# A change to a kernel

A Trainium2 kernel in raw Bass. Each change is traced through the code before it is run; then its result is given, and at the end why.

## The inputs

From the reference program:

~~~python
D_MODEL = 1024
BATCH = 1
SEQ = 256
DEPTH = 2
N_EVEN = (DEPTH + 1) // 2
N_ODD = DEPTH // 2
MLA_HEADS = 8
MLA_Q_RANK = 384
MLA_KV_RANK = 256
MLA_NOPE = 64
MLA_ROPE = 32
MLA_V = 64
MLA_QK = MLA_NOPE + MLA_ROPE
Q_BLOCK = 128
RET_HEADS = 8
RET_DK = 64
RET_DV = 64
RET_CHUNK = 128
RET_DECAY_BASE = 5.0
GLA_HEADS = 4
GLA_DK = 128
GLA_DV = 256
GLA_GATE_RANK = 16
GLA_TAU = 16.0
GLA_CHUNK = 64
D_FF = 2816
CONV_W = 3
ROPE_THETA = 10000.0
EPS = 1e-6
EVEN_SPLIT = (MLA_Q_RANK, MLA_KV_RANK, MLA_ROPE,
              RET_HEADS * RET_DK, RET_HEADS * RET_DK, RET_HEADS * RET_DV, RET_HEADS * RET_DV)
EVEN_IN = MLA_Q_RANK + MLA_KV_RANK + MLA_ROPE + 2 * RET_HEADS * RET_DK + 2 * RET_HEADS * RET_DV
EVEN_OUT = MLA_HEADS * MLA_V + RET_HEADS * RET_DV
ODD_SPLIT = (GLA_HEADS * GLA_DK, GLA_HEADS * GLA_DK, GLA_HEADS * GLA_DV, GLA_HEADS * GLA_DV,
             GLA_GATE_RANK, GLA_GATE_RANK)
ODD_OUT = GLA_HEADS * GLA_DV
GRID_W = 64
CTX_LEN = 256
ATT_HEADS = 8
def setup_inputs(seed=0):
    out = dict(first_inputs(seed))
    for name, value in second_inputs(seed + 1).items():
        if name != "x":
            out[name + "_2"] = value
    return out
def setup_inputs(seed=0):
    import zlib
    import numpy as np
    out = dict(_drawn_inputs(seed))
    spreads = {}
    factors = {'mla_q_norm': 8.0,
     'mla_kv_norm': 8.0,
     'mla_q_head_norm': 8.0,
     'mla_k_head_norm': 8.0,
     'ret_out_norm': 4.107,
     'gla_b_gate_fwd': 3.365,
     'gla_b_gate_bwd': 3.527,
     'gla_out_norm': 3.943,
     'ffn_conv_b': 3.226,
     'norm1_g_2': 7.67,
     'norm2_g_2': 5.42,
     'conv_b_2': 64.0,
     'attn_sink_2': 8.0,
     'g_att_2': 8.0,
     'g_ml_2': 8.0,
     'b_router_2': 6.631,
     'final_g_2': 7.998}
    for name, (base, spread) in spreads.items():
        noise = np.random.default_rng([zlib.crc32(name.encode()), seed]).standard_normal(out[name].shape)
        drawn = base * np.exp(spread * noise) if base else spread * noise
        out[name] = jnp.asarray(drawn.astype(out[name].dtype))
    for name, factor in factors.items():
        out[name] = (out[name] * factor).astype(out[name].dtype)
    return out
~~~

## The kernel

This version passes the check below. Parts that the changes do not touch are left out, as marked.

~~~python
from collections import namedtuple
from contextlib import ExitStack
import numpy as np
import concourse.bass as bass
from concourse import mybir
from concourse.alu_op_type import AluOpType as ALU
ACT = mybir.ActivationFunctionType
AX = mybir.AxisListType
F32 = mybir.dt.float32
I32 = mybir.dt.int32
F32R = mybir.dt.float32r
P = 128
T = 256
TT = T // P
D = 1024
KD = D // P
F = 2816
KF = F // P
EPS = 1e-6
HUGE = 1e30
MH, MQK, MNOPE, MROPE, MV = 8, 96, 64, 32, 64
# ... lines 22 to 24 left out
RH, RD = 8, 64
GH, GK, GV, GC, GR, TAU = 4, 128, 256, 64, 16, 16.0
AH, AG, AD = 8, 2, 64
LH, LK, LV = 4, 64, 128
CAP = 15.0
NE = 8
# ... lines 31 to 35 left out
COLS = {}
NCOLS = 0
# ... lines 38 to 41 left out
    COLS[_name] = NCOLS
# ... lines 43 to 59 left out
NM = 256
# ... lines 61 to 65 left out
    tiles = [weights[p.name][p.at][p.row0:p.row1, p.col0:p.col1].reshape(-1, P, p.col1 - p.col0) for p in parts]
    return np.stack(tiles, 2).transpose(1, 0, 2, 3).reshape(-1)
def expert_pieces(x):
    up = [[Piece(w, (0, x), r * 512, (r + 1) * 512, j * NM, (j + 1) * NM) for w in ("exp_w1_2", "exp_w3_2")]
          for j in range(NP) for r in range(2)]
# ... lines 71 to 74 left out
MOD_PIECES = 48
# ... lines 76 to 81 stand in the diff
    p = np.arange(P)
# ... lines 83 to 122 left out
        self.engine, self.sig, self.order, self.steps, self.told = engine, sig, sig(name), 0, {}
    def step(self, ins):
        ins.then_inc(self.order, 1)
        self.steps += 1
        self.engine.wait_ge(self.order, self.steps)
    def tell(self, ins, name):
        ins.then_inc(self.sig(name), 1)
        self.told[name] = self.told.get(name, 0) + 1
        self.engine.wait_ge(self.sig(name), self.told[name])
    def wait(self, name, n):
        self.engine.wait_ge(self.sig(name), n)
def build(nc, A, out):
    ctx = ExitStack()
    with ctx:
        def sb(name, shape, dt=F32):
            return ctx.enter_context(nc.sbuf_tensor(name, shape, dt))
        sems = {}
        def sig(name):
            if name not in sems:
                sems[name] = ctx.enter_context(nc.semaphore(name))
            return sems[name]
# ... lines 144 to 148 left out
        res = sb("res", [P, 2, KD, T])
        h, h_lo = sb_twice("h", [P, 2, KD, T])
        extra = sb("extra", [P, 2 * KD * T], F32R)
        areaA, areaA_r = sb_twice("areaA", [P, 11280])
        areaB, areaB_r = sb_twice("areaB", [P, 8192])
        temp = sb("temp", [P, 1024])
        cst = sb("cst", [P, NKEEP])
        cols = sb("cols", [P, NCOLS])
        rows = sb("rows", [P, NROWS])
        mods = sb("mods", [P, 2, 48, 2])
        stat = sb("stat", [P, 96])
        passes = sb("passes", [P, 2], I32)
        ps = ctx.enter_context(nc.psum_tensor("ps", [P, 8, 512], F32))
        def keep(name, n):
            return cst[:, CST[name]:CST[name] + n]
# ... lines 164 to 169 stand in the diff
        def area(t, at, *dims):
# ... lines 171 to 224 left out
        g1 = [area(areaA_r, i * KF * T, KF, T) for i in range(2)]
        g2 = area(areaA, 0, KF, 2 * T)
        g2r = [area(areaB_r, 2048 + 4096 * i, 4, 2 * T) for i in range(2)]
# ... lines 228 to 237 left out
        sel8, before, slots, slot = (moe_const[:, a:b] for a, b in ((0, NE * P), (NE * P, NE * P + P),
                                                                    (NE * P + P, NE * P + 2 * P),
                                                                    (NE * P + 2 * P, NE * P + 2 * P + 2)))
# ... lines 241 to 259 left out
        first_split = {}
        block = ctx.enter_context(nc.Block())
        STILES = {0: [2, 3, 0, 1], 1: [2, 3]}
# ... lines 263 to 275 left out
        def _(pe):
            def take(*key, bank=None):
                if bank is None:
                    bank = turn[0] % turn[1]
                    turn[0] += 1
                u = Use(bank, bank_uses[bank])
                bank_uses[bank] += 1
                assert key not in uses, key
                uses[key] = u
                if u.nth:
                    pe.wait_ge(bank_free[bank], u.nth)
                return u
            def full(ins, u):
                ins.then_inc(bank_full[u.bank], 1)
# ... lines 290 to 313 left out
            def mm(o, l, r, start=True, stop=True):
                return pe.matmul(o, l, r, start=start, stop=stop, skip_group_check=True)
            def mm3(o, left, right, start, stop):
# ... lines 317 to 332 stand in the diff
                h_tiles[:] = [h_tiles[1], h_tiles[1] + n * KD]
            def wait_h(hf, k):
                pe.wait_ge(sig("h_lo"), h_tiles[0] + hf * KD + k + 1)
            def project(tag, w, c0, c1, tiles, first=False):
                for j, a in enumerate(range(c0, c1, 512)):
                    b = min(a + 512, c1)
                    us = []
                    for half in range(2):
                        v = split_chunk(Piece(*w, half * 512, (half + 1) * 512, a, b), "p (k c) -> p k c", k=4)
                        for x, t in enumerate(tiles):
                            if half == 0:
                                us.append(take(tag, j, t))
                            for k in range(4):
                                kk = 4 * half + k
                                if first and j == 0:
                                    wait_h(t // 2, kk)
# ... lines 349 to 351 left out
                            if half == 1:
                                full(m, us[x])
# ... lines 354 to 360 stand in the diff
                    for m2 in range(2):
                        u = take(tag, 2 * c + m2)
                        for k in range(KD):
                            if c == 0 and m2 == 0 and k in (0, 4):
                                pe.wait_ge(sig("mixT_ready"), n - (k == 0))
                            m = mm3(ps[:, u.bank, 0:halves * T], lambda s: v[s][:, k, m2 * P:(m2 + 1) * P],
                                    lambda s: hs[s][:, 0:2, k, :] if halves > 1 else hs[s][:, 0, k, :],
# ... lines 368 to 373 stand in the diff
                    for g in range(2):
                        u = take(tag, "mixT", t, g)
                        for j in range(4):
# ... lines 377 to 383 stand in the diff
                    src = [Piece(*w, 0, D, c0 + m0 * P, c0 + (m0 + 1) * P) for w, c0 in (wa, wb)]
# ... lines 385 to 396 stand in the diff
                        for a in range(2):
# ... lines 398 to 406 left out
                if halves == 2:
# ... lines 408 to 429 stand in the diff
                hidden[0] += KF
# ... lines 431 to 470 left out
            def turn_mod(i):
                pe.wait_ge(sig("mod_row"), i + 1)
                u = take("modT", i, bank=6)
                for m2 in range(2):
                    m = mm(ps[:, u.bank, 2 * m2:2 * m2 + 2], modrow[:, i % 2, m2 * P:(m2 + 1) * P], keep("modsel", 2))
                full(m, u)
            filled = [0]
            def fill(n):
                for i in range(filled[0], filled[0] + n):
                    l, c = divmod(i, MOD_PIECES // 2)
                    v = chunk(Piece("w_mod_2", l, 0, D, c * 256, (c + 1) * 256), SLOT, "p (k c) -> p k c", k=8)
                    u = take("mod", i, bank=7)
                    for half in range(2):
                        for strip in range(4):
                            k = 2 * strip + half
                            m = mm(ps[32 * strip:32 * strip + 32, u.bank, 0:256], cond32[:, k, :], v[:, k, :],
                                   half == 0, half == 1)
                    full(m, u)
                    release_with(u)
                    if i:
                        turn_mod(i - 1)
# ... lines 492 to 498 stand in the diff
            fill(FILL["latents"])
# ... lines 500 to 548 left out
            for x in range(RH + 1):
# ... lines 550 to 556 left out
                if x >= 1:
# ... lines 558 to 567 left out
                    if y < RH - 1:
# ... lines 569 to 583 stand in the diff
# ... lines 584 to 614 left out
            for x in range(GH):
# ... lines 616 to 660 left out
# ... lines 661 to 672 stand in the diff
# ... lines 673 to 778 left out
# ... lines 779 to 790 stand in the diff
                us.append(u)
# ... lines 792 to 876 left out
            with pe.Fori(0, n_passes * (NE // 2)) as i:
                for e in range(2):
# ... lines 879 to 906 left out
                    for c in range(KF // 2):
                        v = expert_weights(i, e * CPE + KF + c, "p (k c) -> p k c", k=2)
                        for kk in range(2):
# ... lines 910 to 912 left out
                            for a in range(2):
                                m = mm3(ps[:, 2 + a, :], lambda s: hid[s][:, kt, :],
                                        lambda s: v[s][:, kk, a * 512:(a + 1) * 512], kt == 0, kt == KF - 1)
# ... lines 916 to 922 stand in the diff
            sp.dma_start(cols[:, :], A["cols"]).then_inc(sig("const_loaded"), 16)
            sp.dma_start(rows[:, :], A["rows"].partition_broadcast(P)).then_inc(sig("const_loaded"), 16)
            sp.dma_start(res[:, 0, :, :], A["xT"]).then_inc(sig("x_loaded"), 16)
            at = 0
            for n, (src, view, _, _) in enumerate(chunks):
                if n >= SLOTS:
                    sp.wait_ge(*chunks[n - SLOTS][2])
                end = at + P * size_of(src)
                sp.dma_start(view, A["stream"][at:end].rearrange("(p n) -> p n", p=P)).then_inc(slot_full[n % SLOTS], 16)
                at = end
            def load_expert(pair, n):
                e, c = divmod(n, CPE)
                slot = moe["plan"][n][0]
                sp.dma_start(ring[:, slot, :], A["experts"][pair * 2 + e, c, :, :]).then_inc(slot_full[slot], 16)
            for n in range(SLOTS):
                sp.wait_ge(*chunks[moe["chunk"] + n - SLOTS][2])
                load_expert(0, n)
            sp.wait_ge(sig("passes"), 1)
            last = sp.value_load(passes[0:1, 1:2], min_val=NE // 2 - 1, max_val=NE - 1)
            with sp.Fori(0, last) as i:
                for n in range(SLOTS, 2 * CPE + SLOTS):
                    sem, value, per = moe["plan"][n - SLOTS][2]
                    sp.wait_ge(sem, i * per + value)
                    sp.sem_inc(sig("slot_open"), 1)
                    load_expert((i + n // (2 * CPE)) % (NE // 2), n % (2 * CPE))
            for n in range(SLOTS, 2 * CPE):
                sem, value, per = moe["plan"][n - SLOTS][2]
# ... lines 950 to 955 stand in the diff
# ... lines 956 to 966 left out
            pool.dma_start(areaA[:, 5440:6464], C[:, CST["relp"]:CST["relp"] + 1024]).then_inc(sig("rel_loaded"), 16)
            pool.wait_ge(sig("residual"), 1)
# ... lines 969 to 976 left out
                pool.tensor_tensor(lo, src, hi.bitcast(F32), ALU.subtract).then_inc(sig("hidden_ready"), 1)
# ... lines 978 to 1003 left out
            pool.wait_ge(sig("residual"), 7)
# ... lines 1005 to 1007 left out
            with pool.Fori(0, n_passes * (NE // 2)) as i:
                for e in range(2):
                    for j in range(NP):
# ... lines 1011 to 1015 left out
# ... lines 1016 to 1024 stand in the diff
            return u
        def free(lane, ins, u, name=None):
            ins.then_inc(bank_free[u.bank], 1)
            lane.engine.wait_ge(bank_free[u.bank], u.nth + 1)
            if name:
                lane.engine.sem_inc(sig(name), 1)
# ... lines 1031 to 1054 left out
        def _(act):
# ... lines 1056 to 1069 stand in the diff
                    L.wait("att_m", ITEMS[at.tag] + n + 1)
# ... lines 1071 to 1090 left out
            def hi_upto(n):
                while his[0] < n:
                    weights_hi(his[0])
                    his[0] += 1
# ... lines 1095 to 1110 left out
            def turned_mod(i):
                l, c = divmod(i, MOD_PIECES // 2)
                u = look(act, "modT", i)
                free(L, copy(mods[:, l, 2 * c:2 * c + 2, :], ps[:, u.bank, 0:4].rearrange("p (a b) -> p a b", a=2)), u)
            def fill(n):
                for i in range(filled[0], filled[0] + n):
                    u = look(act, "mod", i)
                    free(L, copy(modrow[:, i % 2, :], ps[:, u.bank, 0:256]), u, "mod_row")
                    if i:
                        turned_mod(i - 1)
                filled[0] += n
# ... lines 1122 to 1130 left out
            L.tell(act.activation(cos, ang, ACT.Sin, scale=0.5), "sin_ready")
# ... lines 1132 to 1138 stand in the diff
            for t in range(TT):
                for i, (a, n) in enumerate(((0, CQ), (CQ, CKV))):
# ... lines 1141 to 1148 stand in the diff
                L.step(act.activation(r, r, ACT.Silu))
            act.sem_inc(sig("rg_ready"), 1)
# ... lines 1151 to 1155 left out
            for half in range(2):
                for t in range(TT):
                    u = look(act, "mla_kv", t, half)
# ... lines 1159 to 1168 stand in the diff
                    u = look(act, "mla", "qT", t, g)
# ... lines 1170 to 1177 left out
                                 ps[:, u.bank, :].rearrange("p (a b) -> p a b", a=4)), u, "ret_T")
# ... lines 1179 to 1210 stand in the diff
            for t in range(TT):
# ... lines 1212 to 1234 left out
            act.sem_inc(sig("gr_ready"), 1)
            for n in range(2 * GH):
                u = look(act, "gla_b", n)
                if n:
                    L.wait("gla_states", n)
# ... lines 1240 to 1259 stand in the diff
                    evacuate(L, copy, hi_upto, j + 2 * i, j + 11, tag, a, b, tiles, 0, dst, "proj_act")
# ... lines 1261 to 1291 left out
                for n, (sq, x, d) in enumerate(lsteps(l)):
# ... lines 1293 to 1297 left out
                    for i in range(ns - 2):
                        L.step(act.activation(lw[n % 2][:, i, :], ps[:, u.bank, 0:T], ACT.Exp,
# ... lines 1300 to 1318 stand in the diff
                        if m >= 2:
# ... lines 1320 to 1352 left out
            with act.Fori(0, n_passes * (NE // 2)) as i:
                expert_hi(i, 0)
                expert_hi(i, 1)
                for e in range(2):
                    for c in range(CPE):
# ... lines 1358 to 1369 left out
                        act.wait_ge(sig("moe_val"), i * (2 * NP) + (n + 1))
# ... lines 1371 to 1377 stand in the diff
            S, TTN, TS, STT = L.step, dve.tensor_tensor, dve.tensor_scalar, dve.scalar_tensor_tensor
            def copy(dst, src):
                return dve.tensor_copy(dst, src)
            def bc(v, axis, shape):
                return v.unsqueeze(axis).broadcast_to(shape)
# ... lines 1383 to 1404 stand in the diff
# ... lines 1405 to 1518 left out
            j = first_split["even_in"]
# ... lines 1520 to 1526 stand in the diff
                    ins = TS(v, v, stat[:, 2 * i + t:2 * i + t + 1], None, ALU.mult)
# ... lines 1528 to 1531 left out
            for t in range(TT):
# ... lines 1533 to 1541 left out
                dve.sem_inc(sig("mla_cT"), 1)
# ... lines 1543 to 1548 left out
            for i, v in enumerate(both):
                S(TTN(sq, v, v, ALU.mult))
# ... lines 1551 to 1557 stand in the diff
                S(TTN(v, v, bc(rows[:, ROWS[g]:ROWS[g] + MQK], 1, [P, 16, MQK]), ALU.mult))
# ... lines 1559 to 1562 left out
                dve.sem_inc(sig("mla_heads"), 1)
# ... lines 1564 to 1593 left out
            for t in range(TT):
# ... lines 1595 to 1597 left out
# ... lines 1598 to 1604 stand in the diff
# ... lines 1605 to 1609 left out
            def add_out(tag):
# ... lines 1611 to 1623 stand in the diff
                    if m >= 2:
                        L.wait("hidden_ready", KF * l + m - 1)
# ... lines 1626 to 1640 left out
# ... lines 1641 to 1647 stand in the diff
# ... lines 1648 to 1670 left out
            for x in range(GH):
                for d in range(2):
# ... lines 1673 to 1688 left out
                    dve.sem_inc(sig("gla_states"), 1)
# ... lines 1690 to 1699 left out
            for t in range(TT):
                v = po[:, t, 0:1024]
# ... lines 1702 to 1708 stand in the diff
# ... lines 1709 to 1712 left out
# ... lines 1713 to 1727 stand in the diff
# ... lines 1728 to 1861 left out
                for t in tiles:
                    for half, dst, nh in ((1, stat[:, 4 * t:4 * t + 4], 4), (0, stat[:, 16 + t:17 + t], 1)):
                        v = mix2[:, t, 512 * half:512 * half + 512]
# ... lines 1865 to 1871 stand in the diff
# ... lines 1872 to 1877 left out
                mixT(f"mix{l}", tiles, lambda f: col("g_att", 4 * l + f) if f < 4 else col("g_ml", 4 * l + f - 4))
                nh = 2 - l
                for m in range(KD):
                    lo_upto(first_split[f"out{l}"] + min(m // 2 + 3, 4))
                    u = look(dve, f"out{l}", m)
                    for hf in range(nh):
# ... lines 1884 to 1886 left out
                        if hf < nh - 1:
# ... lines 1888 to 1893 stand in the diff
                norm(nh, lambda hf, k: gated(l, 4, hf, k), lambda hf, k: gated(l, 3, hf, k), split=l == 0)
                if l == 0:
# ... lines 1896 to 1904 left out
                    for hf in range(2):
                        for q in range(4):
                            u = look(dve, "ffn2", "down", hf, q)
                            for i in range(2):
# ... lines 1909 to 1912 left out
# ... lines 1913 to 1919 stand in the diff
# ... lines 1920 to 2014 left out
            for q in range(4):
                u = look(dve, "moe_acc", q)
                for i in range(2):
# ... lines 2018 to 2021 left out
# ... lines 2022 to 2028 stand in the diff
# ... lines 2029 to 2070 left out
~~~

## The check

Each version is built for the chip and then run in the instruction-level simulator with its race detector on. The run must end, and the outputs must be finite and agree with the reference within bounds. A version can fail by a data race, a semaphore race, a deadlock, NaN or inf, wrong values, a read of memory that it has not written, or a refusal by the build. The simulator fills memory that was never written with NaN and refuses most reads of bytes that still belong to an earlier tile. The race detector takes semaphore waits and drains, with what follows from them, as order. Queue order serves between TensorE's matmuls and transposes, except in the row-tile case below; on another engine it does not order a compute instruction's write after an earlier compute instruction's read, whatever the distance. It also counts as data races, when nothing orders them, two engines on one PSUM bank and 32-partition quadrant, reads included; two matmuls from different row tiles of one tiling mode into one bank and quadrant; and two Pool instructions in which different Q7 cores both read or both write the same 16 partitions, the cores being counted from each operand's start partition. A wait on an engine's compute instruction covers its earlier compute instructions. Most reads of SBUF or PSUM bytes last written under another tensor's name are refused, padding included.

## Change 1, to the kernel above

~~~diff
--- before.py
+++ after.py
@@ -76,6 +76,10 @@
 FILL = {"start": 3, "latents": 2, "heads": 7, "attention": 16, "ret_rope": 3, "even_mix": 2, "ffn0": 1, "odd": 1,
         "gla_gates": 2, "gla": 8, "odd_mix": 2, "ffn1": 1}
 assert sum(FILL.values()) == MOD_PIECES
+ONE = [(0, q) for q in range(4)]
+NORM = {"even": ONE, "ffn0": ONE, "odd": ONE, "ffn1": ONE, "n1_0": [(1, q) for q in range(4)] + ONE,
+        "n2_0": [(hf, q) for q in range(4) for hf in range(2)], "n1_1": ONE + [(1, q) for q in range(4)],
+        "n2_1": ONE, "final": ONE}
 MIXED = {"even": 0, "odd": 2, "mix0": 4, "mix1": 8}
 def constants():
     c = np.zeros((P, NCST), np.float32)
@@ -164,6 +168,8 @@
         def col(name, i):
             return cols[:, COLS[name] + i:COLS[name] + i + 1]
         ident, ones = keep("ident", P), keep("ones", P)
+        rstds = areaA[:, 10368:10880]
+        warm = sb("warm", [P, 1])
         eps = keep("eps", 1)
         hflat = h[:, :, :, :].rearrange("p a k t -> p (a k t)")
         spare = h[:, 1, :, :].rearrange("p k t -> p (k t)")
@@ -317,16 +323,22 @@
                 mm(o, left(0), right(0), start, False)
                 mm(o, left(0), right(1), False, False)
                 return mm(o, left(1), right(0), False, stop)
-            def sum_squares(tag, halves):
-                pe.wait_ge(sig("squares_ready"), norm_count[0] + 1)
-                norm_count[0] += 1
-                u = take("norm", tag, bank=4 if tag == "final" else None)
-                n = len(halves)
-                for k in range(KD):
-                    m = mm(ps[:, u.bank, 0:n * T], ones, h[:, 0:n, k, :] if n > 1 else h[:, 0, k, :],
-                           k == 0, k == KD - 1)
-                full(m, u)
-            norm_count = [0]
+            squared = [0]
+            def sum_squares(tag, a=0, b=None):
+                steps = NORM[tag]
+                for i in range(a, len(steps) if b is None else b):
+                    if i == 0:
+                        sum_squares.u = take("norm", tag, bank={"final": 4, "n1_0": 0}.get(tag))
+                    u, hf = sum_squares.u, steps[i][0]
+                    squared[0] += 1
+                    pe.wait_ge(sig("square"), squared[0])
+                    for kk in range(2):
+                        m = mm(ps[:, u.bank, hf * T:(hf + 1) * T], ones, temp[:, (2 * (i % 2) + kk) * T:(2 * (i % 2) + kk + 1) * T],
+                               i == 0 and kk == 0, kk == 1 and hf not in [x[0] for x in steps[i + 1:]])
+                    if i < len(steps) - 1:
+                        m.then_inc(sig("square_used"), 1)
+                    else:
+                        full(m, u)
             hs = (h_hi, h_lo)
             h_tiles = [0, 0]
             def h_split(n):
@@ -354,7 +366,7 @@
                         if half == 0:
                             release(m)
                     release_with(us[-1])
-            def out_project(tag, w, halves, n):
+            def out_project(tag, w, halves, n, norm):
                 first_split[tag] = len(splits)
                 for c in range(4):
                     v = split_chunk(Piece(*w, 0, D, c * 256, (c + 1) * 256), "p (k c) -> p k c", k=8)
@@ -368,6 +380,8 @@
                                     k == 0, k == KD - 1)
                         full(m, u)
                     release_with(u)
+                    if c in (1, 2):
+                        sum_squares(norm, (c - 1) * halves, c * halves)
             def transpose_mix(tag, src, tiles):
                 for t in tiles:
                     pe.wait_ge(sig("mix_ready"), MIXED[tag] + t + 1)
@@ -377,7 +391,7 @@
                             f = 4 * g + j
                             m = pe.transpose(ps[:, u.bank, j * P:(j + 1) * P], src[:, t, f * P:(f + 1) * P], ident)
                         full(m, u)
-            def ffn(tag, wa, wb, wd, halves, first_bank):
+            def ffn(tag, wa, wb, wd, halves, early=lambda: None):
                 first_split[tag] = len(splits)
                 h_split(halves)
                 for m0 in range(KF):
@@ -385,12 +399,12 @@
                     v = split_chunk(src, "p (k a c) -> p k a c", k=8, a=2)
                     if halves == 1:
                         u = take(tag, "up", m0, bank=m0 % 4)
-                        for a in range(2):
-                            for k in range(KD):
-                                if m0 == 0 and a == 0:
-                                    wait_h(0, k)
+                        for k in range(KD):
+                            if m0 == 0:
+                                wait_h(0, k)
+                            for a in range(2):
                                 m = mm3(ps[:, u.bank, a * T:(a + 1) * T], lambda s: v[s][:, k, a, :],
-                                        lambda s: hs[s][:, 0, k, :], k == 0, k == KD - 1)
+                                        lambda s: hs[s][:, 0, k, :], k == 0 and a == 0, k == KD - 1)
                         full(m, u)
                         release_with(u)
                     else:
@@ -408,22 +422,27 @@
                     ffn2_down.append(len(chunks))
                 for c in range(KF // 2):
                     v = split_chunk(Piece(*wd, c * 256, (c + 1) * 256, 0, D), "p (k c) -> p k c", k=2)
-                    for kk in range(2):
+                    tail = c == KF // 2 - 1
+                    if tail:
+                        early()
+                    every = [(hf, m0) for hf in range(halves) for m0 in range(KD)]
+                    order = [(kk, x) for x in every for kk in range(2)] if tail else [(kk, x) for kk in range(2) for x in every]
+                    pe.wait_ge(sig("hidden_ready"), hidden[0] + 2 * c + (2 if tail else 1))
+                    for n, (kk, (hf, m0)) in enumerate(order):
                         kt = 2 * c + kk
-                        pe.wait_ge(sig("hidden_ready"), hidden[0] + kt + 1)
-                        for hf in range(halves):
-                            for m0 in range(KD):
-                                if (hf, m0 // 2) not in us:
-                                    us[hf, m0 // 2] = take(tag, "down", hf, m0 // 2, bank=(4 + m0 // 2 + 4 * hf) % 8)
-                                u = us[hf, m0 // 2]
-                                m = mm3(ps[:, u.bank, (m0 % 2) * T:(m0 % 2 + 1) * T],
-                                        lambda s: v[s][:, kk, m0 * P:(m0 + 1) * P],
-                                        lambda s: (g1[s][:, kt, :] if halves == 1
-                                                   else g2r[s][:, kt % 4, hf * T:(hf + 1) * T]),
-                                        kt == 0 and m0 % 2 == 0, kt == KF - 1)
-                                if kt == KF - 1 and m0 % 2 == 1:
-                                    full(m, u)
-                    if c < KF // 2 - 1:
+                        if not tail and n == len(every):
+                            pe.wait_ge(sig("hidden_ready"), hidden[0] + kt + 1)
+                        if (hf, m0 // 2) not in us:
+                            us[hf, m0 // 2] = take(tag, "down", hf, m0 // 2, bank=(4 + m0 // 2 + 4 * hf) % 8)
+                        u = us[hf, m0 // 2]
+                        m = mm3(ps[:, u.bank, (m0 % 2) * T:(m0 % 2 + 1) * T],
+                                lambda s: v[s][:, kk, m0 * P:(m0 + 1) * P],
+                                lambda s: (g1[s][:, kt, :] if halves == 1
+                                           else g2r[s][:, kt % 4, hf * T:(hf + 1) * T]),
+                                kt == 0 and m0 % 2 == 0, kt == KF - 1)
+                        if kt == KF - 1 and m0 % 2 == 1:
+                            full(m, u)
+                    if not tail:
                         release(m)
                     else:
                         release_with(u)
@@ -492,7 +511,7 @@
                 filled[0] += n
             pe.wait_ge(sig("cond_ready"), 1)
             fill(FILL["start"])
-            sum_squares("even", [0])
+            sum_squares("even")
             first_split["even_in"] = len(splits)
             h_split(1)
             project("even_in", ("w_in_even", 0), 0, EVEN["end"], range(TT), True)
@@ -569,15 +588,20 @@
                         m.then_inc(sig("ret_pv"), 1)
             fill(FILL["even_mix"])
             transpose_mix("even", mix0, range(TT))
-            out_project("even_out", ("w_out_even", 0), 1, 2 * (MIXED["even"] + TT))
+            out_project("even_out", ("w_out_even", 0), 1, 2 * (MIXED["even"] + TT), "ffn0")
             def first_ffn(l):
+                sum_squares(f"ffn{l}", 2)
                 fill(FILL[f"ffn{l}"])
-                sum_squares(f"ffn{l}", [0])
+                if l == 1:
+                    turn_mod(MOD_PIECES - 1)
                 up = ("ffn_w_up", l)
-                ffn(f"ffn{l}", (up, 0), (up, F), ("ffn_w_down", l), 1, 4)
+                if l == 0:
+                    ffn("ffn0", (up, 0), (up, F), ("ffn_w_down", 0), 1)
+                else:
+                    ffn("ffn1", (up, 0), (up, F), ("ffn_w_down", 1), 1, lambda: sum_squares("n1_0", 0, 4))
             first_ffn(0)
+            sum_squares("odd")
             fill(FILL["odd"])
-            sum_squares("odd", [0])
             first_split["odd_in"] = len(splits)
             h_split(1)
             project("odd_in", ("w_in_odd", 0), 0, ODD["end"], range(TT), True)
@@ -661,12 +685,11 @@
                 full(m, u)
             fill(FILL["odd_mix"])
             transpose_mix("odd", po, range(TT))
-            out_project("odd_out", ("w_out_odd", 0), 1, 2 * (MIXED["odd"] + TT))
+            out_project("odd_out", ("w_out_odd", 0), 1, 2 * (MIXED["odd"] + TT), "ffn1")
             first_ffn(1)
-            turn_mod(MOD_PIECES - 1)
             turn[1] = 8
             for l in range(2):
-                sum_squares(f"n1_{l}", [0, 1])
+                sum_squares(f"n1_{l}", 4 if l == 0 else 0)
                 w = ("w_in_2", l)
                 xs, both = range(TT), range(4)
                 first_split[f"in{l}"] = len(splits)
@@ -779,12 +802,12 @@
                 turn[0] = 0
                 tiles = both if l == 0 else xs
                 transpose_mix(f"mix{l}", mix2, tiles)
-                out_project(f"out{l}", ("w_out_2", l), 2 if l == 0 else 1, 2 * (MIXED[f"mix{l}"] + len(tiles)))
-                sum_squares(f"n2_{l}", [0, 1] if l == 0 else [0])
+                out_project(f"out{l}", ("w_out_2", l), 2 if l == 0 else 1, 2 * (MIXED[f"mix{l}"] + len(tiles)), f"n2_{l}")
+                sum_squares(f"n2_{l}", 4 if l == 0 else 2)
                 if l == 1:
                     pe.wait_ge(sig("h_ready"), 8)
                 else:
-                    ffn("ffn2", (("ffn_w1_2", 0), 0), (("ffn_w3_2", 0), 0), ("ffn_w2_2", 0), 2, 4)
+                    ffn("ffn2", (("ffn_w1_2", 0), 0), (("ffn_w3_2", 0), 0), ("ffn_w2_2", 0), 2)
             us = []
             for t in range(TT):
                 u = take("router", t)
@@ -916,7 +939,7 @@
                         m.then_inc(sig("moe_down"), 1)
             pe.wait_ge(sig("yexp"), n_passes * NE + 1)
             scatter(n_passes * NE, True)
-            sum_squares("final", [0])
+            sum_squares("final")
         @block.sync
         def _(sp):
             sp.dma_start(cst[:, :], A["consts"][:, 0:NKEEP]).then_inc(sig("const_loaded"), 16)
@@ -950,6 +973,10 @@
                 sp.wait_ge(sem, last * per + value)
                 sp.sem_inc(sig("slot_open"), 1)
                 load_expert(NE // 2 - 1, n)
+            for i in range(4):
+                sp.wait_ge(sig("out_ready"), i + 1)
+                sp.dma_start(out[:, 2 * i:2 * i + 2, :], h[:, 0, 2 * i:2 * i + 2, :]).then_inc(sig("out_stored"), 16)
+            sp.wait_ge(sig("out_stored"), 64)
         @block.gpsimd
         def _(pool):
             C = A["consts"]
@@ -1016,9 +1043,6 @@
                         pool.wait_ge(sig("moe_hi"), i * (2 * NP) + (n + 1))
                         pool.tensor_tensor(lo, mturn[:, n % 2, :], hi.bitcast(F32),
                                            ALU.subtract).then_inc(sig("moe_hidden"), 1)
-            pool.wait_ge(sig("out_ready"), 1)
-            pool.dma_start(out, h[:, 0, :, :]).then_inc(sig("out_stored"), 16)
-            pool.wait_ge(sig("out_stored"), 16)
         def look(engine, *key):
             u = uses[key]
             engine.wait_ge(bank_full[u.bank], u.nth + 1)
@@ -1056,14 +1080,35 @@
             L = Lane(act, sig, "act_step")
             def copy(dst, src):
                 return act.activation(dst, src, ACT.Copy)
-            def rstd(dst, src, n):
-                L.step(act.activation(dst, src, ACT.Ln, bias=eps, scale=1.0 / n))
-            def norm(tag, n, before):
-                act.wait_ge(*before)
-                L.tell(act.activation(h[:, 0:n, :, :], res[:, 0:n, :, :], ACT.Square), "squares_ready")
-                u = look(act, "norm", tag)
-                free(L, act.activation(temp[:, 0:n * T], ps[:, u.bank, 0:n * T], ACT.Ln, bias=eps, scale=1.0 / D), u)
-                L.tell(act.activation(temp[:, 0:n * T], temp[:, 0:n * T], ACT.Exp, scale=-0.5), "rstd_ready")
+            added = [0]
+            def squares(tag, a=0, b=None):
+                steps = NORM[tag]
+                for i in range(a, len(steps) if b is None else b):
+                    hf, q = steps[i]
+                    if tag == "even":
+                        L.wait("x_loaded", 16)
+                    elif tag == "n1_0" and hf == 1:
+                        L.wait("ctx_loaded", 16)
+                    else:
+                        added[0] += 1
+                        L.wait("res_part", added[0])
+                    if i >= 2:
+                        L.wait("square_used", squares.before + i - 1)
+                    L.tell(act.activation(temp[:, 512 * (i % 2):512 * (i % 2) + 512],
+                                          res[:, hf, 2 * q:2 * q + 2, :].rearrange("p a b -> p (a b)"), ACT.Square),
+                           "square")
+                    if i == len(steps) - 1:
+                        squares.before += len(steps) - 1
+            squares.before = 0
+            def preload(function):
+                L.step(act.activation(warm[:, :], ones[:, 0:1], function))
+            def root(tag, a=0):
+                squares(tag, a)
+                u, n = look(act, "norm", tag), T * len({hf for hf, _ in NORM[tag]})
+                free(L, act.activation(rstds[:, 0:n], ps[:, u.bank, 0:n], ACT.Sqrt, bias=eps, scale=1.0 / D), u,
+                     "root_ready")
+            def rstd(v, n):
+                L.step(act.activation(v, v, ACT.Sqrt, bias=eps, scale=1.0 / n))
             def attend(at):
                 k0 = at.keys
                 for n, (t, hd) in enumerate(at.items):
@@ -1132,7 +1177,8 @@
             fill(FILL["start"])
             j = first_split["even_in"]
             hi_upto(j + 2)
-            norm("even", 1, (sig("x_loaded"), 16))
+            preload(ACT.Sqrt)
+            root("even")
             h_rounded(1)
             evacuate(L, copy, hi_upto, j, j + 12, "even_in", 0, EVEN["end"], range(TT), 0, lambda t, a, b: pe_[:, t, a:b], "proj_act")
             L.wait("proj_dve", PROJ["even_in"])
@@ -1141,8 +1187,8 @@
                     L.step(act.activation(spare[:, 0:n], pe_[:, t, a:a + n], ACT.Square,
                                           accum_out=stat[:, 2 * i + t:2 * i + t + 1]))
             for i, n in enumerate((CQ, CKV)):
-                rstd(stat[:, 2 * i:2 * i + 2], stat[:, 2 * i:2 * i + 2], n)
-            L.tell(act.activation(stat[:, 0:4], stat[:, 0:4], ACT.Exp, scale=-0.5), "mla_c_rstd")
+                rstd(stat[:, 2 * i:2 * i + 2], n)
+            act.sem_inc(sig("mla_c_rstd"), 1)
             fill(FILL["latents"])
             for t in range(TT):
                 r = pe_[:, t, EVEN["rg"]:EVEN["end"]]
@@ -1159,10 +1205,12 @@
                     dst = kv[:, t, 4 * half:4 * half + 4, :].rearrange("p a b -> p (a b)")
                     free(L, copy(dst, ps[:, u.bank, :]), u)
             act.sem_inc(sig("mla_qkv"), 1)
+            preload(ACT.Sqrt)
             fill(2)
             L.wait("mla_sumsq", 1)
-            rstd(stat[:, 0:32], stat[:, 0:32], MQK)
-            L.tell(act.activation(stat[:, 0:32], stat[:, 0:32], ACT.Exp, scale=-0.5), "mla_rstd")
+            rstd(stat[:, 0:32], MQK)
+            act.sem_inc(sig("mla_rstd"), 1)
+            preload(ACT.Exp)
             fill(FILL["heads"] - 2)
             for t in range(TT):
                 for g in range(2):
@@ -1179,32 +1227,44 @@
             for x in range(RH):
                 L.wait("ret_e", x + 1)
                 L.tell(act.activation(decay[:, x % 2, :, :], decay[:, x % 2, :, :], ACT.Exp), "ret_d")
+            preload(ACT.Sqrt)
             L.wait("ret_sumsq", 1)
-            rstd(stat[:, 0:16], stat[:, 0:16], RD)
-            L.tell(act.activation(stat[:, 0:16], stat[:, 0:16], ACT.Exp, scale=-0.5), "ret_rstd")
-            def project_out(tag, mix, tiles, gain):
+            rstd(stat[:, 0:16], RD)
+            act.sem_inc(sig("ret_rstd"), 1)
+            def project_out(tag, mix, tiles, gain, norm, n, after=None):
                 j = first_split[tag]
                 hi_upto(j + 2)
                 mixT_hi(mix, tiles, gain)
                 hi_upto(j + 4)
+                squares(norm, 0, n)
+                if after is not None:
+                    hi_upto(after + 1)
+                squares(norm, n, 2 * n)
+                if after is not None:
+                    hi_upto(after + 2)
+                root(norm, 2 * n)
             fill(FILL["even_mix"])
-            project_out("even_out", "even", range(TT), lambda f: col("ret_g", f - 4) if f >= 4 else None)
+            project_out("even_out", "even", range(TT), lambda f: col("ret_g", f - 4) if f >= 4 else None,
+                        "ffn0", 1, first_split["ffn0"])
             def ffn1(l):
                 fill(FILL[f"ffn{l}"])
                 j = first_split[f"ffn{l}"]
-                hi_upto(j + 2)
-                norm(f"ffn{l}", 1, (sig("residual"), 1 + 2 * l))
                 h_rounded(1)
+                if l == 1:
+                    turned_mod(MOD_PIECES - 1)
+                    act.sem_inc(sig("mod_done"), 1)
                 for m in range(CPE):
                     hi_upto(j + min(m + 3, CPE))
                     if m < KF:
                         L.wait("conv1", KF * l + m + 1)
                         L.tell(act.activation(fsil[:, m % 2, 0:T], fconv[:, m % 2, 0:T], ACT.Silu), "silu1")
+                    if m == KF:
+                        preload(ACT.Sqrt)
             ffn1(0)
-            fill(FILL["odd"])
             j = first_split["odd_in"]
             hi_upto(j + 2)
-            norm("odd", 1, (sig("residual"), 2))
+            root("odd")
+            fill(FILL["odd"])
             h_rounded(1)
             evacuate(L, copy, hi_upto, j, j + 14, "odd_in", 0, ODD["end"], range(TT), 0, lambda t, a, b: po[:, t, a:b], "proj_act")
             L.wait("proj_dve", PROJ["odd_in"])
@@ -1240,20 +1300,19 @@
                 L.step(act.activation(gex[:, 0:2, :], ps[:, u.bank, :].rearrange("p (a b) -> p a b", a=2), ACT.Exp))
                 free(L, act.activation(gex[:, 2, :], ps[:, u.bank, T:2 * T], ACT.Exp, scale=-1.0), u, "gla_ex")
                 fill(FILL["gla"] // (2 * GH))
+            preload(ACT.Sqrt)
             L.wait("gla_sumsq", 1)
-            rstd(stat[:, 0:8], stat[:, 0:8], GV)
-            L.tell(act.activation(stat[:, 0:8], stat[:, 0:8], ACT.Exp, scale=-0.5), "gla_rstd")
+            rstd(stat[:, 0:8], GV)
+            act.sem_inc(sig("gla_rstd"), 1)
             fill(FILL["odd_mix"])
-            project_out("odd_out", "odd", range(TT), lambda f: col("gla_g", f))
+            project_out("odd_out", "odd", range(TT), lambda f: col("gla_g", f), "ffn1", 1,
+                        first_split["ffn1"])
             ffn1(1)
-            turned_mod(MOD_PIECES - 1)
-            act.sem_inc(sig("mod_done"), 1)
+            squares("n1_0", 0, 4)
             for l in range(2):
-                if l == 0:
-                    L.wait("ctx_loaded", 16)
                 j = first_split[f"in{l}"]
                 hi_upto(j + 2)
-                norm(f"n1_{l}", 2, (sig("residual"), 4 + 2 * l))
+                root(f"n1_{l}", 4 if l == 0 else 0)
                 h_rounded(2)
                 before, after = in_stages(l)
                 for i, (tag, a, b, tiles, dst) in enumerate(before):
@@ -1300,19 +1359,20 @@
                                               bias=lc[:, STILES[sq][i], 0, d, x:x + 1], scale=-1.0))
                     act.sem_inc(bank_free[u.bank], 1)
                     act.sem_inc(sig("lexp"), 1)
+                preload(ACT.Sqrt)
                 L.wait("merge_sumsq", l + 1)
-                rstd(stat[:, 0:16], stat[:, 0:16], LV)
-                rstd(stat[:, 16:20], stat[:, 16:20], 512)
-                L.tell(act.activation(stat[:, 0:20], stat[:, 0:20], ACT.Exp, scale=-0.5), "merge_rstd")
+                rstd(stat[:, 0:16], LV)
+                rstd(stat[:, 16:20], 512)
+                act.sem_inc(sig("merge_rstd"), 1)
                 project_out(f"out{l}", f"mix{l}", range(4) if l == 0 else range(TT),
-                            lambda f: col("g_att", 4 * l + f) if f < 4 else col("g_ml", 4 * l + f - 4))
-                if l == 0:
-                    hi_upto(first_split["ffn2"] + 2)
-                norm(f"n2_{l}", 2 - l, (sig("residual"), 5 + 2 * l))
+                            lambda f: col("g_att", 4 * l + f) if f < 4 else col("g_ml", 4 * l + f - 4),
+                            f"n2_{l}", 2 - l, first_split["ffn2"] if l == 0 else None)
                 if l == 0:
                     h_rounded(2)
                     for m in range(CPE):
                         hi_upto(first_split["ffn2"] + min(m + 3, CPE))
+                        if m == KF:
+                            preload(ACT.Sqrt)
                         if m >= KF:
                             continue
                         u = look(act, "ffn2", "up", m, 0)
@@ -1371,7 +1431,8 @@
                         act.activation(msil[:, b, :], ps[:, b, 0:NM], ACT.Silu).then_inc(sig("moe_silu"), 1)
                         if c // 2:
                             turned(i, n - 1)
-            norm("final", 1, (sig("residual"), 8))
+            preload(ACT.Sqrt)
+            root("final")
         @block.vector
         def _(dve):
             L = Lane(dve, sig, "dve_step")
@@ -1383,22 +1444,30 @@
             norms = [0]
             def norm(n, gain, shift=None, name="h_ready", split=False):
                 norms[0] += 1
-                L.wait("rstd_ready", norms[0])
+                rs = rstds[:, 0:n * T]
+                L.wait("root_ready", norms[0])
+                S(dve.reciprocal(rs, rs))
                 for i in range(n * KD):
                     hf, k = divmod(i, KD)
                     if shift:
                         if k % 4 == 0:
                             S(TTN(h[:, hf, k:k + 4, :], res[:, hf, k:k + 4, :],
-                                  bc(temp[:, hf * T:(hf + 1) * T], 1, [P, 4, T]), ALU.mult))
+                                  bc(rs[:, hf * T:(hf + 1) * T], 1, [P, 4, T]), ALU.mult))
                         ins = TS(h[:, hf, k, :], h[:, hf, k, :], gain(hf, k), shift(hf, k), ALU.mult, ALU.add)
                     else:
                         ins = STT(out=h[:, hf, k, :], in0=res[:, hf, k, :], scalar=gain(hf, k),
-                                  in1=temp[:, hf * T:(hf + 1) * T], op0=ALU.mult, op1=ALU.mult)
+                                  in1=rs[:, hf * T:(hf + 1) * T], op0=ALU.mult, op1=ALU.mult)
                     if split:
                         L.tell(ins, "h_raw")
                     else:
                         S(ins)
-                dve.sem_inc(sig(name), 1)
+                    if name == "out_ready" and k % 2:
+                        dve.sem_inc(sig(name), 1)
+                if name != "out_ready":
+                    dve.sem_inc(sig(name), 1)
+            def inverted(name, n, v):
+                L.wait(name, n)
+                S(dve.reciprocal(v, v))
             def weights_lo(j):
                 s, n = splits[j] % SLOTS, size_of(chunks[splits[j]][0])
                 L.wait("weights_hi", j + 1)
@@ -1520,7 +1589,7 @@
             lo_upto(j + 2)
             norm(1, lambda hf, k: col("mix_even", k), split=True)
             evacuate(L, copy, lo_upto, j, j + 12, "even_in", 0, EVEN["end"], range(TT), 1, lambda t, a, b: pe_[:, t, a:b], "proj_dve")
-            L.wait("mla_c_rstd", 1)
+            inverted("mla_c_rstd", 1, stat[:, 0:4])
             for t in range(TT):
                 for i, (a, n) in enumerate(((0, CQ), (CQ, CKV))):
                     v = pe_[:, t, a:a + n]
@@ -1551,7 +1620,7 @@
                 ins = dve.tensor_reduce(stat[:, 16 * i:16 * i + 16], sq, AX.X, ALU.add)
                 S(ins)
             dve.sem_inc(sig("mla_sumsq"), 1)
-            L.wait("mla_rstd", 1)
+            inverted("mla_rstd", 1, stat[:, 0:32])
             t1, t2 = (area(spare, 1536 + 256 * i, TT, MH, 16) for i in range(2))
             for i, (v, v4, g) in enumerate(((both[0], qh, "qh"), (both[1], kx, "kh"))):
                 S(TTN(v, v, bc(stat[:, 16 * i:16 * i + 16], 2, [P, 16, MQK]), ALU.mult))
@@ -1598,7 +1667,7 @@
                 S(dve.tensor_reduce(stat[:, 8 * t:8 * t + 8], temp[:, 512:1024].rearrange("p (a b) -> p a b", a=8),
                                     AX.X, ALU.add))
             dve.sem_inc(sig("ret_sumsq"), 1)
-            L.wait("ret_rstd", 1)
+            inverted("ret_rstd", 1, stat[:, 0:16])
             L.wait("rg_ready", 1)
             for t in range(TT):
                 v = mix0[:, t, 512:1024]
@@ -1611,13 +1680,26 @@
                 for m in range(KD):
                     lo_upto(first_split[tag] + min(m // 2 + 3, 4))
                     u = look(dve, tag, m)
-                    free(L, TTN(res[:, 0, m, :], ps[:, u.bank, 0:T], res[:, 0, m, :], ALU.add), u)
+                    free(L, TTN(res[:, 0, m, :], ps[:, u.bank, 0:T], res[:, 0, m, :], ALU.add), u,
+                         "res_part" if m % 2 else None)
                 dve.sem_inc(sig("residual"), 1)
             add_out("even_out")
+            def modulations():
+                L.wait("mod_done", 1)
+                bm = cols[:, COLS["b_mod"]:COLS["b_mod"] + 96]
+                m = mods[:, :, :, :].rearrange("p l c x -> p (l c) x")
+                S(TTN(m, m, bc(bm, 2, [P, 96, 2]), ALU.add))
+                for l in range(2):
+                    for j, name in ((1, "norm1"), (4, "norm2")):
+                        g = cols[:, COLS[name] + 8 * l:COLS[name] + 8 * l + 8]
+                        m = mods[:, l, 8 * j:8 * j + 8, :]
+                        S(STT(out=m, in0=m, scalar=1.0, in1=bc(g, 2, [P, 8, 2]), op0=ALU.add, op1=ALU.mult))
             def ffn1(l):
                 j = first_split[f"ffn{l}"]
                 lo_upto(j + 2)
                 norm(1, lambda hf, k: col("ffn", 8 * l + k), split=True)
+                if l == 1:
+                    modulations()
                 def product(m):
                     u = uses[f"ffn{l}", "up", m]
                     L.wait("silu1", KF * l + m + 1)
@@ -1641,7 +1723,7 @@
                 for q in range(4):
                     u = look(dve, f"ffn{l}", "down", 0, q)
                     v = res[:, 0, 2 * q:2 * q + 2, :].rearrange("p a b -> p (a b)")
-                    free(L, TTN(v, ps[:, u.bank, :], v, ALU.add), u)
+                    free(L, TTN(v, ps[:, u.bank, :], v, ALU.add), u, "res_part")
                 dve.sem_inc(sig("residual"), 1)
             ffn1(0)
             j = first_split["odd_in"]
@@ -1702,7 +1784,7 @@
                 S(TTN(temp[:, :], v, v, ALU.mult))
                 S(dve.tensor_reduce(stat[:, 4 * t:4 * t + 4], temp[:, :].rearrange("p (a b) -> p a b", a=4), AX.X, ALU.add))
             dve.sem_inc(sig("gla_sumsq"), 1)
-            L.wait("gla_rstd", 1)
+            inverted("gla_rstd", 1, stat[:, 0:8])
             L.wait("gr_ready", 1)
             for t in range(TT):
                 v = po[:, t, 0:1024]
@@ -1713,15 +1795,6 @@
             mixT("odd", range(TT), lambda f: col("gla_g", f))
             add_out("odd_out")
             ffn1(1)
-            L.wait("mod_done", 1)
-            bm = cols[:, COLS["b_mod"]:COLS["b_mod"] + 96]
-            m = mods[:, :, :, :].rearrange("p l c x -> p (l c) x")
-            S(TTN(m, m, bc(bm, 2, [P, 96, 2]), ALU.add))
-            for l in range(2):
-                for j, name in ((1, "norm1"), (4, "norm2")):
-                    g = cols[:, COLS[name] + 8 * l:COLS[name] + 8 * l + 8]
-                    m = mods[:, l, 8 * j:8 * j + 8, :]
-                    S(STT(out=m, in0=m, scalar=1.0, in1=bc(g, 2, [P, 8, 2]), op0=ALU.add, op1=ALU.mult))
             def gated(l, j, hf, m):
                 return mods[:, l, 8 * j + m, hf:hf + 1]
             for l in range(2):
@@ -1865,7 +1938,7 @@
                         S(TTN(temp[:, 512:1024], v, v, ALU.mult))
                         S(dve.tensor_reduce(dst, temp[:, 512:1024].rearrange("p (a b) -> p a b", a=nh), AX.X, ALU.add))
                 dve.sem_inc(sig("merge_sumsq"), 1)
-                L.wait("merge_rstd", l + 1)
+                inverted("merge_rstd", l + 1, stat[:, 0:20])
                 L.wait("o_ready", l + 1)
                 for t in tiles:
                     v = mix2[:, t, 512:1024]
@@ -1888,6 +1961,8 @@
                             S(ins)
                         else:
                             free(L, ins, u)
+                        if m % 2:
+                            dve.sem_inc(sig("res_part"), 1)
                 dve.sem_inc(sig("residual"), 1)
                 if l == 0:
                     lo_upto(first_split["ffn2"] + 2)
@@ -1913,7 +1988,7 @@
                                 if i == 0:
                                     S(ins)
                                 else:
-                                    free(L, ins, u)
+                                    free(L, ins, u, "res_part")
                     dve.sem_inc(sig("residual"), 1)
             L.tell(dve.memset(temp[:, 0:512], 0.0), "zero_ready")
             iota = cst[:, CST["iota8"]:CST["iota8"] + 8]
@@ -2022,7 +2097,7 @@
                     if i == 0:
                         S(ins)
                     else:
-                        free(L, ins, u)
+                        free(L, ins, u, "res_part")
             dve.sem_inc(sig("residual"), 1)
             norm(1, lambda hf, k: col("final", k), name="out_ready")
     return [c[0] for c in chunks]
~~~

### Trace

1. The hunks, in order.
   - `NORM` lists (half, quarter) steps for each norm.
   - `rstds = areaA[:, 10368:10880]` and `warm` `[P,1]` are added.
   - `sum_squares` becomes incremental, reading `temp`, with semaphores `square` and `square_used`. "n1_0" takes bank 0 and "final" bank 4.
   - `out_project` gains `norm`.
   - `ffn` up reorders k and a, with one start per bank. Down gets a tail order and `early`.
   - Fill, `sum_squares` and `turn_mod(47)` move.
   - The output store moves from Pool to SP, in four pieces.
   - ACT gets `squares`, `preload`, `root`, and `rstd` by Sqrt. `project_out` interleaves them.
   - DVE gets the reciprocal of `rstds`, `inverted`, `res_part` increments, and an earlier `modulations`.

2. Do the `res_part` counts match? `add_out` gives one per odd m, so 4. Each ffn down gives 4. out0 gives one per hf at odd m, so 8. ffn2 down gives 2·4 = 8, out1 gives 4, and the MoE end gives 4. ACT consumes ffn0 4, odd 4, ffn1 4, n1_0 4 (its hf=1 steps wait on `ctx_loaded`), n2_0 8, n1_1 8, n2_1 4, final 4. The order inside n2_0 is q outer, hf inner; DVE walks m outer, hf inner, so after m=1 come (0,0), (1,0). In n1_1 it is hf outer, q inner, as in the ffn2 loop. Each increment follows a completed add, because `step` and `free` wait first. This matches.

3. Is `temp` safe as two square buffers? Step i writes columns 512·(i%2). For i=2 ACT waits `square_used` ≥ before+1, which PE gives after step 0's second matmul; for i=3, before+2. The last step gives `full` instead. PE increments len−1 per norm, and `squares.before` grows by len−1 at the last step. "n1_0" is split 0–4 and 4–8, with `before` unchanged until step 7, so i=4 waits before+3, the use of step 3 (its buffer's step 2 is earlier on PE). Across norms, ACT's `look` on the norm bank in `root` covers the last PE reads. DVE's next use of `temp` follows `root_ready`. Closed by that `look`.

4. Can ACT write `temp` under a live DVE use? For most norms the square follows `res_part`, which DVE gives after its earlier work. The exception is `squares("n1_0", 0, 4)`, which waits only for `ctx_loaded` and ACT's own loop. On the printed lines, the last trips of DVE's `product(m)` may still run there. On the printed lines ACT's loop uses `fsil` and `fconv`. `g2r` starts at column 2048 of areaB, which leaves room for two `[2,512]` buffers, but their definitions are left out. No printed line puts ffn work in `temp`. The loading of `res[:,1]` is left out as well; only `ctx_loaded` 16 shows.

5. Does `rstds` overlap live bytes? `g1[1]` spans 5632..11264, so `rstds` lies in kt 18..20 of the low half; `g2` spans 0..11264 as well. "odd" `root` writes after `look` on the norm bank, whose last matmul follows all down matmuls on PE, so `g1` is finished with. For n1_0 the last half waits `res_part` after down completion. For n1_1 the down matmuls have waited every `hidden_ready`, so `g2` has been read. Going forward, DVE's `norm` tells `h_raw` per tile with completion, and up matmuls depend on that, so hidden writes come after the `rs` reads. Each root writes 0:n under the name areaA before DVE reads it under areaA, so the alias rule is met. In "even", `pe_` occupies 2·2720 = 5440 columns and the load from `relp` on ends at 6464; po needs 2·3104 = 6208. The MoE placements are left out.

6. Do the PSUM flags hold? The norm group sets start only at i=0, kk=0. For two halves, the second half's first matmul finds its columns' bits clear and overwrites, as the Trainium skill states on its PSUM page. In the up projection, start is at k=0, a=0; a=1's first matmul has start False onto columns whose bits that start cleared. It overwrites and later adds. The former restart per a would have broken this k-outer order; the changed condition is right.

7. Is an open norm bank taken again? In `out_project` the norm takes one bank after c=1, and only four further takes follow before it finishes. For out0, with `turn[0] = 0` and eight banks, the transposes take 0..7, outputs 0..3, norm 4, outputs 5, 6, 7, 0. In n1_0, bank 0's previous use is up m0=20, freed by DVE without ACT's square; the down groups hold banks 4..7. For `turn_mod(47)`, bank 6 is used before the down group takes it, and ACT frees it after `h_rounded(1)`, before the loop. These close.

8. Can the interleaving deadlock? For ffn0, PE after c=1 needs square 0, which needs `res_part` from c=0; ACT has issued `hi_upto(j + 4)`, so DVE's `lo_upto` can proceed. After c=2 PE needs square 1; ACT first does `hi_upto(after + 1)`, whose chunk is five past the first output chunk, one fill between. With S slots its load needs release of output chunk 5−S, met by c=0..2 for S ≥ 3. The next, `after+2`, needs 6−S, met by c=3. The "odd" case is alike: `hi_upto(j+2)` needs the ffn chunk before the fill, again S ≥ 3. The value of SLOTS is left out. Fill orders agree: both engines finish the norm, then fill, for ffn0, odd and ffn1. `modulations` comes after DVE's `norm`, so `h_rounded` can finish, `turned_mod` runs, and `mod_done` rises.

9. Does down keep its waits? Non-tail c waits 2c+1, then at n = len(every) waits kt+1 = 2c+2. Tail c=10 waits 22. Each m0 then runs kk=0, kk=1; kt=21 with odd m0 fills the bank. With halves=2, tail `g2r` slots 0 and 1 were last read by c=8, so both can be produced. `early` squares wait only ACT, which finishes its loop after splitting the tail chunk; c=9 is released before.

10. Are the small pieces legal? Sqrt with a bias column and reciprocal run on ACT and DVE over SBUF or PSUM fp32. `warm` is written from `ones`, and each write is followed by a step wait. `inverted` follows ACT's `sem_inc`, which comes after the stepped Sqrt. Final `norm` raises `out_ready` at k=1,3,5,7, each after the DVE step wait; SP stores pairs and waits only for the total 64, so no partial wait on a shared DMA semaphore exists. Both removed Pool waits have their SP counterparts.

11. The riskiest new access is the early n1_0 square into `temp`, together with `rstds` inside `areaA`. The first closes on printed lines by `square_used` and the `look`, the second by the norm bank's `look` and `h_raw`. What remains rests on left-out placements and SLOTS. The forecast is a pass.

Verdict before the run: it passes the check (chance of passing: 72 in 100).

### Result

The version passed the check. It also gave the right result on a Trainium2 chip.

## Why change 1 passed

A near version deadlocked:

~~~text
DeadlockException: Deadlock detected!
simulate(): machine quiescent with 7 timeline(s) still parked — deadlock:
  Core 0: PE waits for ACT, ACT waits for PE.
  The program has branches, so an instruction said to be still to come may never run.
  Core 0: PE is stuck at I-5794 (EventSemaphore, just before kernel.py:321): bank4_free (Sem112) is 25 and must be >= 26. ACT I-15827 (Activation, kernel.py:1108) would add 1, but comes 16 instructions after I-15796, where ACT is stuck; 44 more instructions would add to it.
[cut]
~~~

From that version to this one:

~~~diff
--- before.py
+++ after.py
@@ -329,5 +329,5 @@
                 for i in range(a, len(steps) if b is None else b):
                     if i == 0:
-                        sum_squares.u = take("norm", tag, bank=4 if tag == "final" else None)
+                        sum_squares.u = take("norm", tag, bank={"final": 4, "n1_0": 0}.get(tag))
                     u, hf = sum_squares.u, steps[i][0]
                     squared[0] += 1
~~~

The easiest place to break is the early norm. `early()` runs at the tail chunk of the ffn1 down projection, and there `sum_squares("n1_0", 0, 4)` calls `take` for a bank. The down groups have held banks 4 to 7 since c=0, by `bank=(4 + m0 // 2 + 4 * hf) % 8`. Their last matmuls, and so the DVE frees, come only after `early()` returns. A norm placed in one of those banks makes PE wait for its own later matmuls.

`bank={"final": 4, "n1_0": 0}.get(tag)` prevents this. Bank 0 was last used by the up projection at m0=20, which DVE can free without the down result.

The near version passed `None`, so the rotation chose the bank. Its message has PE stuck on `bank4_free`, 25 where 26 is needed. The ACT instruction it names fits `root`'s evacuation of the norm bank, which lies behind the squares. ACT most likely waits there for `square_used`, which PE has not given. The missing 26th free is likely DVE's for the down group, since the norm's own free would come after it. The rule that a bank is retaken only after its earlier use is freed comes from the code's `take`.

The trace in hindsight. The forecast was right. Step 7 decided it: it put the norm in bank 0 while "the down groups hold banks 4..7".

Step 3 is false in "i=4 waits before+3, the use of step 3": three increments cover steps 0, 1 and 2, so it is the use of step 2.

Step 4 is false in "waits only for `ctx_loaded` and ACT's own loop": i=2 and i=3 also wait on `square_used`. It also names one exception where there are two: the squares of "even" wait for `x_loaded`, not for `res_part`.

Step 9 is false in "`early` squares wait only ACT": `take` also waits for bank 0's free, which DVE gives after the up product.

The pass settles, for the simulator's run, the doubts in steps 4, 5 and 8 that rested on left-out placements and on SLOTS; the chip run adds a correct result.

To carry over. When a matmul group is opened early, inside another group that is still accumulating, check that its bank is none of those held by the open group, because their frees come only after matmuls that PE has yet to issue.
